# A change to a kernel

A Trainium2 kernel in Tile for eight cores. Each change is traced through the code before it is run; then its result is given, and at the end why.

## The inputs

From the reference program:

~~~python
D_MODEL = 1024
BATCH = 1
SEQ = 1024
DEPTH = 1
N_MEM = 256
D_MIX = D_MODEL
POOL_WIDTH = D_MIX // 4
POOL_WINDOWS = (2, 4, 8, 16)
POOL_GROUP = POOL_WIDTH // 4
CONV_WIDTH = D_MIX // 4
CONV_KSIZE = 31
NSA_WIDTH = D_MIX - POOL_WIDTH - CONV_WIDTH
HEAD_DIM = 64
N_HEADS = NSA_WIDTH // HEAD_DIM
N_KV = 2
Q_PER_KV = N_HEADS // N_KV
KV_WIDTH = N_KV * HEAD_DIM
CMP_LEN = 32
CMP_STRIDE = 16
CMP_HIDDEN = 256
SEL_BLOCK = 64
N_SELECT = 16
WINDOW = 512
Q_BLOCK = 128
N_BRANCH = 3
N_BUCKETS = 32
MAX_EXACT = 16
MAX_DISTANCE = 128
XA_HEADS = 4
XA_HEAD_DIM = D_MODEL // XA_HEADS
D_FF = 4 * D_MODEL
EPS = 1e-6
NEG_INF = -1e30
FORCE = 1e30
IN_SPLITS = (POOL_WIDTH, 2 * CONV_WIDTH, NSA_WIDTH, 6 * KV_WIDTH, N_HEADS * N_BRANCH)
D_IN = POOL_WIDTH + 2 * CONV_WIDTH + NSA_WIDTH + 6 * KV_WIDTH + N_HEADS * N_BRANCH
kernel_name = 'hybrid_pool_conformer_nsa_decoder'
~~~

The reference program's inputs, by name, type and shape, before any split over the cores:

~~~text
x: bfloat16 [1, 1024, 1024]
mem: bfloat16 [1, 256, 1024]
rel_bias: bfloat16 [32, 8]
mix_pre_g: bfloat16 [1, 1024]
mix_post_g: bfloat16 [1, 1024]
w_in: bfloat16 [1, 1024, 2072]
pool_w: bfloat16 [1, 4, 64, 64]
pool_scale: bfloat16 [1, 256]
conv_w: bfloat16 [1, 31, 256]
conv_b: bfloat16 [1, 256]
conv_ln_g: bfloat16 [1, 256]
conv_ln_b: bfloat16 [1, 256]
conv_pw: bfloat16 [1, 256, 256]
cmp_k_pos: bfloat16 [1, 32, 64]
cmp_k_w1: bfloat16 [1, 2048, 256]
cmp_k_w2: bfloat16 [1, 256, 64]
cmp_v_pos: bfloat16 [1, 32, 64]
cmp_v_w1: bfloat16 [1, 2048, 256]
cmp_v_w2: bfloat16 [1, 256, 64]
w_out: bfloat16 [1, 1024, 1024]
xa_pre_g: bfloat16 [1, 1024]
xa_post_g: bfloat16 [1, 1024]
mem_g: bfloat16 [1, 1024]
xa_wq: bfloat16 [1, 1024, 1024]
xa_wk: bfloat16 [1, 1024, 1024]
xa_wv: bfloat16 [1, 1024, 1024]
xa_wo: bfloat16 [1, 1024, 1024]
mlp_pre_g: bfloat16 [1, 1024]
mlp_post_g: bfloat16 [1, 1024]
mlp_w1: bfloat16 [1, 1024, 4096]
mlp_w2: bfloat16 [1, 4096, 1024]
~~~

## The kernel

This version passes the check below. Parts that the changes do not touch are left out, as marked.

~~~python
import contextlib
import itertools
import math
import numpy as np
import ml_dtypes
from concourse import bass, mybir
BF = mybir.dt.bfloat16
F32 = mybir.dt.float32
ACT = mybir.ActivationFunctionType
ALU = mybir.AluOpType
AX = mybir.AxisListType
NEG = -1e30
EPS = 1e-6
ALL8 = ("core_a", "core_b", "hbm")
def input_shard_spec():
    cols = (None, None, ALL8)
    head = ("core_a", "core_b")
    hcols = (None, None, head)
    return {"x": (None, ALL8, None), "xa_wq": hcols, "xa_wk": hcols, "xa_wv": hcols, "xa_wo": (None, head, None), "mem": (None, "hbm", None),
            "mlp_w1": cols, "mlp_w2": (None, ALL8, None)}
def _bucket(n):
    n = np.maximum(n, 0)
    nf = np.maximum(n, 1).astype(np.float32)
    large = 16 + (np.log(nf / np.float32(16)) / np.float32(math.log(128 / 16)) * np.float32(16)).astype(np.int32)
    return np.where(n < 16, n, np.minimum(large, 31))
def _onehot(dist):
    b = _bucket(dist)
    e = np.zeros((33,) + dist.shape, np.float32)
    for i in range(32):
        e[i] = (b == i)
    e[31] -= 1.0
    ok = dist >= 0
    e[:, ~ok] = 0.0
    e[32] = ~ok
    return e
def kernel(tc, ins, outs):
    nc = tc.nc
    bf16 = ml_dtypes.bfloat16
    P = 128
    GRP = [list(range(8))]
# ... lines 41 to 43 left out
    q = np.arange(128)
    m3 = np.where(q[None, :] > q[:, None], 0.0, NEG).astype(np.float32)
    c128 = np.concatenate([ident, anti, m3, swap], 1).astype(bf16)
    e_near = _onehot(255 - np.arange(384))
    e_cmp = _onehot(q[None, :] - 16 * np.arange(46, 63)[:, None] + 865).reshape(33, -1)
    c33 = np.concatenate([e_near, e_cmp], 1).astype(bf16)
    mtab = np.concatenate([np.full(896, NEG), np.zeros(1024)]).astype(np.float32).astype(bf16)
# ... lines 51 to 53 left out
    rbase = 1.0 / win
    rfirst = 1.0 / np.minimum(t1[None, :], win[:, None])
    rc_tab = np.stack([rfirst] + [np.repeat(rbase[:, None], 128, 1)] * 7)
    rc_tab = rc_tab.reshape(8, 2, 128, 128).transpose(0, 2, 1, 3).reshape(8, 128, 256).astype(np.float32)
    d_c128 = nc.inline_tensor(c128, name="kc128")
# ... lines 59 to 62 left out
    wrow = nc.dram_tensor("wrow", [8, 384], BF)
    g_ = lambda n: ins[n][0]
    x, mem, out = ins["x"][0], ins["mem"][0], outs[0][0]
    mm = nc.tensor.matmul
    tr = nc.tensor.transpose
    V, A, G, S = nc.vector, nc.scalar, nc.gpsimd, nc.sync
    with contextlib.ExitStack() as top:
        keep = top.enter_context(tc.sbuf_pool(name="keep", bufs=1))
        psH = top.enter_context(tc.psum_pool(name="psH", bufs=1))
        psO = top.enter_context(tc.psum_pool(name="psO", bufs=1))
        psGs = contextlib.ExitStack()
        psG = psGs.enter_context(tc.psum_pool(name="psG", bufs=2))
        psF = psGs.enter_context(tc.psum_pool(name="psF", bufs=2))
        G_ = lambda: psG.tile([P, 1024], F32, name="G")
        Hb = psH.tile([P, 1024], BF, name="H")
        turn = [0]
        def H_():
            turn[0] ^= 1
            return Hb[:, 512 * turn[0]:512 * turn[0] + 512]
        O_ = lambda: psO.tile([P, 512], F32, name="O")
        F_ = lambda: psF.tile([P, 512], F32, name="F")
        def FB_():
            return F_()[:].bitcast(BF)
        early = contextlib.ExitStack()
        ep = early.enter_context(tc.sbuf_pool(name="ep", bufs=1, side="right"))
        e2 = early.enter_context(tc.sbuf_pool(name="e2", bufs=2, side="right"))
        e3 = early.enter_context(tc.sbuf_pool(name="e3", bufs=3, side="right"))
        e4 = early.enter_context(tc.sbuf_pool(name="e4", bufs=4, side="right"))
        pws = contextlib.ExitStack()
        pw = pws.enter_context(tc.sbuf_pool(name="pw", bufs=1))
        xo = keep.tile([P, 1024], BF, name="xo")
        S.dma_start(out=xo[:], in_=x)
        gB = pw.tile([P, 1024], BF, name="gB")
        A.dma_start(out=gB[:], in_=ins["mix_pre_g"][0:1, :].broadcast_to([P, 1024]))
        cst = keep.tile([P, 512], BF, name="cst")
        A.dma_start(out=cst[:], in_=d_c128[:, :])
        I, J, M3, SW = (cst[:, 128 * i:128 * i + 128] for i in range(4))
        w_in = g_("w_in").rearrange("(k p) n -> p k n", p=P)
        win_t = pw.tile([P, 8, 2072], BF, name="win_t")
        def load_w(c0, c1, k0=0, k1=8):
            return S.dma_start(out=win_t[:, k0:k1, c0:c1], in_=w_in[:, k0:k1, c0:c1])
        rb = ep.tile([33, 8], BF, name="rb")
        e33 = pw.tile([33, 384 + 17 * 128], BF, name="e33")
        rbs = pw.tile([32, 8], BF, name="rbs")
# ... lines 107 to 110 left out
        vec = pw.tile([64, 128], BF, name="vec")
        vec2 = ep.tile([24, 128], BF, name="vec2")
        cw = g_("conv_w")
        S.dma_start(out=vec[0:62, :], in_=cw.rearrange("t (b c) -> b t c", b=2))
        PSC, G_XA, G_MEM, G_MLP = 62, 64, 72, 80
# ... lines 116 to 124 left out
        wz = keep.tile([P, 128], BF, name="wz")
        V.memset(wz[:], 0.0)
        nhalf = keep.tile([P, 1], F32, name="nhalf")
# ... lines 128 to 130 left out
        warm = ep.tile([P, 1], F32, name="warm")
        A.activation(warm[:], nhalf[:], ACT.Exp)
        def spin(n, pin=False):
            t = F_()
            for i in range(n):
                one = mm(t[:, 0:512].rearrange("p (a b) -> p a b", a=4), lhsT=wz[:, 0:128], rhs=wz[:].unsqueeze(1).broadcast_to([P, 4, 128]), start=True, stop=True)
                if pin and i == 0:
                    tc.keep_in_program_order(one)
        def zero(t2d):
            G.memset(t2d.bitcast(F32), 0.0)
        kvall = ep.tile([P, 15, 512], BF, name="kvall")
        callt = ep.tile([P, 15, 16], BF, name="callt")
        mallA = keep.tile([P, 8, 1024], BF, name="mallA")
        mallB = keep.tile([P, 8, 1024], BF, name="mallB")
        qpad = ep.tile([P, 8, 128], BF, name="qpad")
        hal = ep.tile([P, 9, 256], BF, name="hal")
        zero(hal[:, 0, :])
        kx = [ep.tile([P, 1728], BF, name=f"kx{g}") for g in range(2)]
# ... lines 149 to 153 left out
        biasc = ep.tile([P, 8, 64], BF, name="biasc")
        zero(biasc[:].rearrange("p a b -> p (a b)"))
        def rstd_of(ss, n, pool, name, parts=P):
            r = pool.tile([parts, 1], F32, name=name)
            G.tensor_scalar(r[:], ss, 1.0 / n, EPS, op0=ALU.mult, op1=ALU.add)
            G.tensor_tensor(r[:], r[:], nhalf[0:parts, :], op=ALU.pow)
            return r
        ssx = ep.tile([P, 1], F32, name="ssx")
        A.activation(G_()[:], xo[:], ACT.Square, accum_out=ssx[:])
        rx = rstd_of(ssx[:], 1024, ep, "rx")
        xn = gB
# ... lines 165 to 168 left out
        wsb = ep.tile([8, 384], BF, name="wsb")
        V.tensor_copy(wsb[:], bn[0:8, 0:384])
        S.dma_start(out=wrow[:, :], in_=wsb[:])
        near = ep.tile([P, 8, 256], BF, name="near")
        vecT = keep.tile([P, 88], F32, name="vecT")
        for i in range(2):
            V.tensor_scalar(xn[:, 512 * i:512 * i + 512], xn[:, 512 * i:512 * i + 512], rx[:], None, op0=ALU.mult)
        hT = ep.tile([P, 8, 160], BF, name="hT")
        for i in range(2):
# ... lines 178 to 182 left out
            if i == 0:
                V.tensor_copy(dst, src)
            else:
                A.copy(dst, src)
        c1 = contextlib.ExitStack()
        cc = c1.enter_context(tc.collective(replica_groups=GRP, shared_outs=[kvall[:, 7:15, :], hal[:, 1:9, :], callt[:, 7:15, :], mallA[:], mallB[:]], sems=5))
        def gather(dst, src, i):
            inc = cc.remote_dma_broadcast_einops(dst, src, remote_sem=cc.sems[i], repeat="R p f -> S p R f")
            cc.wait_inc(cc.sems[i], inc, acquire=[dst])
        hls = ep.tile([P, 256], BF, name="hls")
# ... lines 193 to 197 left out
        kvs = ep.tile([P, 512], BF, name="kvs")
        kv, vv_ = F_(), O_()
        for k in range(8):
            for s, c0 in enumerate((1536, 1792)):
# ... lines 202 to 206 left out
        mark = ep.tile([1, 1], F32, name="mark")
        with tc.manual_schedule(engines={mybir.EngineType.Pool}):
            gather(kvall[:, 7:15, :], kvs[:], 0)
            sent = G.memset(mark[:], 0.0)
# ... lines 211 to 213 left out
        bdp = [ep.tile([P, 128], BF, name=f"bdp{b}") for b in range(2)]
        for b in range(2):
            zero(bdp[b][:])
        onesr = ep.tile([1, 128], BF, name="onesr")
        G.memset(onesr[:], 2.0)
        def behind(one, other):
            tc.add_manual_dep(one.ins, other.ins.name, mybir.DependencyInfo(mybir.DependencyClass.NoSync, mybir.DependencyReason.DATA), reason="engine order")
            return one
        def after(dma, other):
            tc.add_manual_dep(dma.ins, other.ins.name, mybir.DependencyInfo(mybir.DependencyClass.Sync, mybir.DependencyReason.DATA), reason="queue order")
            return dma
# ... lines 225 to 228 left out
        posr = ep.tile([32, 128], BF, name="posr")
        wbuf = ep.tile([P, 8192], BF, name="wbuf")
        cw1 = [wbuf[:, 4096 * i:4096 * i + 4096].rearrange("p (c n) -> p c n", n=256) for i in range(2)]
        cw2 = [ep.tile([P, 2, 64], BF, name=f"cw2{i}") for i in range(2)]
        for i, n in enumerate(("k", "v")):
            S.dma_start(out=posr[16 * i:16 * i + 16, :], in_=g_(f"cmp_{n}_pos").rearrange("(a b) d -> a (b d)", b=2))
        for i, n in enumerate(("k", "v")):
            after(S.dma_start(out=cw1[i], in_=g_(f"cmp_{n}_w1").rearrange("(c p) n -> p c n", p=P)), sent)
            after(S.dma_start(out=cw2[i][:], in_=g_(f"cmp_{n}_w2").rearrange("(c p) n -> p c n", p=P)), sent)
        after(load_w(0, 768, 0, 4), sent)
        after(load_w(0, 768, 4, 8), sent)
        for i, n in enumerate(["xa_pre_g", "mem_g", "mlp_pre_g"]):
            after(S.dma_start(out=vec2[8 * i:8 * i + 8, :], in_=g_(n).rearrange("(a b) -> a b", b=128)), sent)
        rc = ep.tile([P, 2, 128], F32, name="rc")
        after(S.dma_start(out=rc[:].rearrange("p a b -> p (a b)"), in_=d_rc[bass.ds(pid, 1), :, :].rearrange("a p b -> p (a b)")), sent)
        pw_ = g_("pool_w")
        for b in range(2):
            after(S.dma_start(out=bdp[b][0:64, 0:64], in_=pw_[2 * b]), sent)
            after(S.dma_start(out=bdp[b][64:128, 64:128], in_=pw_[2 * b + 1]), sent)
        cb = ep.tile([1, 256], BF, name="cb")
        after(S.dma_start(out=cb[:], in_=ins["conv_b"][:, :]), sent)
        diag = ep.tile([P, 2, 31, 128], BF, name="diag")
        def tap(eng, i):
            b, t = divmod(i, 31)
            if eng is A:
                A.activation(diag[:, b, t, :], I, ACT.Copy, scale=vecT[:, i:i + 1])
            else:
                eng.tensor_scalar(diag[:, b, t, :], I, vecT[:, i:i + 1], None, op0=ALU.mult)
        oq = G_()
        for j in range(4):
            for k in range(8):
                for g in range(2):
                    c0 = 768 + 256 * g + 64 * j
                    mm(oq[64 * g:64 * g + 64, 128 * j:128 * j + 128], lhsT=win_t[:, k, c0:c0 + 64], rhs=hT[:, k, 32:160], start=(k == 0), stop=(k == 7))
        for k in range(8):
            mm(oq[:, 512:536], lhsT=hT[:, k, 32:160], rhs=win_t[:, k, 2048:2072], start=(k == 0), stop=(k == 7))
        bw = F_()
        for j in range(17):
            mm(bw[:, 8 * j:8 * j + 8], lhsT=e33[:, 384 + 128 * j:512 + 128 * j], rhs=rb[:, :], start=True, stop=True)
        V.tensor_copy(biasc[:, :, 47:64], bw[:, 0:136].rearrange("p (j h) -> p h j", h=8))
        A.mul(qpad[0:64, 0:4, :].rearrange("p a b -> p (a b)"), oq[0:64, 0:512], 0.125)
        V.tensor_scalar(qpad[64:128, 4:8, :].rearrange("p a b -> p (a b)"), oq[64:128, 0:512], 0.125, None, op0=ALU.mult)
        gate = ep.tile([P, 3, 8], F32, name="gate")
        A.activation(gate[:], oq[:, 512:536].rearrange("p (h b) -> p b h", b=3), ACT.Tanh, scale=0.5)
        V.tensor_scalar(gate[:], gate[:], 0.5, 0.5, op0=ALU.mult, op1=ALU.add)
        mixT = keep.tile([P, 8, 128], BF, name="mixT")
        hc = ep.tile([P, 2, 160], BF, name="hc")
        cs = ep.tile([P, 16], BF, name="cs")
        blk = ep.tile([P, 2, 16, 16], BF, name="blk")
        us = [ep.tile([P, 160], F32, name=f"u{b}") for b in range(2)]
        def compress_keys():
            okc, okw = F_(), F_()
            for i in range(2):
                for k in range(8):
                    mm(okc[:, 160 * i:160 * i + 160], lhsT=win_t[:, k, 1280 + 128 * i:1408 + 128 * i], rhs=hT[:, k, :], start=(k == 0), stop=(k == 7))
                if i == 0:
                    yield
            okc3 = okc[:, 0:320].rearrange("p (i t) -> p i t", i=2)
            kcT = ep.tile([P, 2, 160], BF, name="kcT")
            kp = ep.tile([P, 2, 2, 160], BF, name="kp")
            A.copy(kcT[:], okc3)
            behind(V.tensor_copy(kp[0:64, :, 0, :], okc3[0:64]), kw0)
            V.tensor_copy(kp[64:128, :, 1, 0:159], okc3[64:128, :, 1:160])
            yield
            mm(okw[:, 0:320], lhsT=SW, rhs=kcT[:].rearrange("p i t -> p (i t)"), start=True, stop=True)
            okw3 = okw[:, 0:320].rearrange("p (i t) -> p i t", i=2)
            A.copy(kp[0:64, :, 1, :], okw3[0:64])
            V.tensor_copy(kp[64:128, :, 0, 0:159], okw3[64:128, :, 1:160])
            yield
            tp = FB_()
            tr(tp[:, 0:32], posr[:, :], I[0:32, 0:32])
            posT = ep.tile([P, 32], BF, name="posT")
            behind(V.tensor_copy(posT[:], tp[:, 0:32]), kw0)
            for i in range(2):
                for c8 in range(2):
                    o_ = 16 + 16 * c8
                    for g in range(2):
                        src = kp[:, i, g, o_:o_ + 128].rearrange("p (b c h) -> p c b h", c=8, h=2)[:, :, :, 0]
                        V.tensor_tensor(blk[:, i, 8 * c8:8 * c8 + 8, 8 * g:8 * g + 8], src,
                                        posT[:, 16 * i + 8 * c8:16 * i + 8 * c8 + 8].unsqueeze(2).broadcast_to([P, 8, 8]), op=ALU.add)
            yield
        def projections():
            pu = F_()
            for b in range(2):
                for k in range(8):
                    mm(pu[:, 160 * b:160 * b + 160], lhsT=win_t[:, k, 128 * b:128 * b + 128], rhs=hT[:, k, :], start=(k == 0), stop=(k == 7))
                A.copy(us[b][:], pu[:, 160 * b:160 * b + 160])
                yield
            for b in range(2):
                pa = F_()
                for hf, c0 in enumerate((256 + 128 * b, 512 + 128 * b)):
                    for k in range(8):
                        mm(pa[:, 160 * hf:160 * hf + 160], lhsT=win_t[:, k, c0:c0 + 128], rhs=hT[:, k, :], start=(k == 0), stop=(k == 7))
                    if hf == 0:
                        yield
                tg = e2.tile([P, 160], F32, name="tg")
                A.activation(tg[:], pa[:, 160:320], ACT.Tanh, scale=0.5)
                V.scalar_tensor_tensor(hc[:, b, :], tg[:], 1.0, pa[:, 0:160], op0=ALU.add, op1=ALU.mult)
                yield
        def compress():
            oh = F_()
            for i in range(2):
                for hh in range(2):
                    c0 = 32 * i + 16 * hh
                    for c in range(16):
                        mm(oh[:, c0:c0 + 16], lhsT=cw1[i][:, c, 128 * hh:128 * hh + 128], rhs=blk[:, i, c, :], start=(c == 0), stop=(c == 15))
                    yield
            z = ep.tile([P, 64], F32, name="z")
            z2 = ep.tile([P, 64], F32, name="z2")
            V.tensor_copy(z[:], oh[:, 0:64])
            V.tensor_tensor(z2[:], z[:], z[:], op=ALU.mult)
            V.tensor_scalar(z2[:], z2[:], 0.044715, 1.0, op0=ALU.mult, op1=ALU.add)
            V.tensor_tensor(z2[:], z2[:], z[:], op=ALU.mult)
            A.activation(z2[:], z2[:], ACT.Tanh, scale=math.sqrt(2 / math.pi))
            yield
            hid = ep.tile([P, 64], BF, name="hid")
            V.scalar_tensor_tensor(hid[:], z2[:], 1.0, z[:], op0=ALU.add, op1=ALU.mult)
            yield
            o = F_()
            for i in range(2):
                for g in range(2):
                    for hh in range(2):
                        c0 = 32 * i + 16 * hh + 8 * g
                        mm(o[64 * g:64 * g + 64, 8 * i:8 * i + 8], lhsT=cw2[i][:, hh, :], rhs=hid[:, c0:c0 + 8], start=(hh == 0), stop=(hh == 1))
            A.mul(cs[:], o[:, 0:16], 0.5)
            gather(callt[:, 7:15, :], cs[:], 1)
            yield
        def pool_mix():
            dfs = []
            for b in range(2):
                s = [us[b]]
                for i in range(2 + 2 * b):
                    d = 1 << i
                    n = ep.tile([P, 160], F32, name=f"s{i}")
                    lo = (2 << i) - 1
                    V.tensor_tensor(n[:, lo:160], s[-1][:, lo:160], s[-1][:, lo - d:160 - d], op=ALU.add)
                    s.append(n)
                mean = e2.tile([P, 128], F32, name="mean")
                V.tensor_tensor(mean[0:64, :], s[-2][0:64, 32:160], rc[0:64, b, :], op=ALU.mult)
                V.tensor_tensor(mean[64:128, :], s[-1][64:128, 32:160], rc[64:128, b, :], op=ALU.mult)
                df = e2.tile([P, 128], BF, name="df")
                V.tensor_tensor(df[:], mean[:], us[b][:, 32:160], op=ALU.subtract)
                dfs.append(df)
                yield
            op_ = F_()
            for b in range(2):
                mm(op_[:, 128 * b:128 * b + 128], lhsT=bdp[b][:], rhs=dfs[b][:], start=True, stop=True)
                A.activation(mixT[:, b, :], op_[:, 128 * b:128 * b + 128], ACT.Copy, scale=vecT[:, PSC + b:PSC + b + 1])
            yield
        def conv_mix():
            for i in range(62):
                tap((V, A, V)[i % 3], i)
            yield
            ocv = F_()
            for b in range(2):
                for t in range(31):
                    mm(ocv[:, 128 * b:128 * b + 128], lhsT=hc[:, b, 2 + t:130 + t], rhs=diag[:, b, t, :], start=(t == 0), stop=False)
                    if t % 8 == 7:
                        yield
                mm(ocv[:, 128 * b:128 * b + 128], lhsT=onesr[:], rhs=cb[:, 128 * b:128 * b + 128], start=False, stop=True)
            st = ep.tile([P, 6], F32, name="st")
            mv = ep.tile([P, 2], F32, name="mv")
            V.bn_stats(st[:], ocv[:, 0:256])
            V.bn_aggr(mv[:], st[:])
            rl = ep.tile([P, 1], F32, name="rl")
            G.tensor_scalar(rl[:], mv[:, 1:2], 4.0 * EPS, None, op0=ALU.add)
            G.tensor_tensor(rl[:], rl[:], nhalf[:], op=ALU.pow)
            yield
            cv = e2.tile([P, 256], F32, name="cv")
            V.tensor_scalar(cv[:], ocv[:, 0:256], mv[:, 0:1], rl[:], op0=ALU.subtract, op1=ALU.mult)
            V.tensor_tensor(cv[:], cv[:], lng[:], op=ALU.mult)
            V.tensor_tensor(cv[:], cv[:], lnb[:], op=ALU.add)
            th2 = e2.tile([P, 256], F32, name="cv")
            A.activation(th2[:], cv[:], ACT.Tanh, scale=0.5)
            yield
            sl = ep.tile([P, 256], BF, name="sl")
            V.scalar_tensor_tensor(sl[:], th2[:], 1.0, cv[:], op0=ALU.add, op1=ALU.mult)
            yield
            tsl = FB_()
            for b in range(2):
                tr(tsl[:, 128 * b:128 * b + 128], sl[:, 128 * b:128 * b + 128], I)
            slT = ep.tile([P, 256], BF, name="slT")
            V.tensor_copy(slT[:], tsl[:, 0:256])
            yield
            opw = F_()
            for b in range(2):
                for k in range(2):
                    mm(opw[:, 128 * b:128 * b + 128], lhsT=pwt[:, k, 128 * b:128 * b + 128], rhs=slT[:, 128 * k:128 * k + 128], start=(k == 0), stop=(k == 1))
            A.mul(mixT[:, 2:4, :].rearrange("p a b -> p (a b)"), opw[:, 0:256], 0.5)
            yield
        mT = ep.tile([P, 8, 128], BF, name="mT")
        kvT = ep.tile([P, 2, 2, 128], BF, name="kvT")
        wqT = ep.tile([P, 2, 1024], BF, name="wqT")
        msA = mT
        msB = wqT[:, 0]
        memt = ep.tile([P, 1024], BF, name="memt")
        wkv = wbuf[:, 0:6144].rearrange("p (w k n) -> p w k n", w=3, k=8)
        woh = wbuf[:, 6144:8192].rearrange("p (k n) -> p k n", k=2)
        lng = ep.tile([P, 256], BF, name="lng")
        lnb = ep.tile([P, 256], BF, name="lnb")
        after(S.dma_start(out=lng[:], in_=ins["conv_ln_g"][0:1, :].broadcast_to([P, 256])), sent)
        after(S.dma_start(out=lnb[:], in_=ins["conv_ln_b"][0:1, :].broadcast_to([P, 256])), sent)
        pwt = ep.tile([P, 2, 256], BF, name="pwt")
        after(S.dma_start(out=pwt[:], in_=g_("conv_pw").rearrange("(k p) n -> p k n", p=P)), sent)
        after(S.dma_start(out=memt[:], in_=mem), sent)
        def memkv():
            for i, n in enumerate(("xa_wk", "xa_wv", "xa_wq")):
                S.dma_start(out=wkv[:, i], in_=g_(n).rearrange("(k p) n -> p k n", p=P))
            S.dma_start(out=woh, in_=g_("xa_wo").rearrange("(k p) n -> p k n", p=P))
            vt = FB_()
            tr(vt[:, 0:24], vec2[:, :], I[0:24, 0:24])
            V.tensor_copy(vecT[:, 64:88], vt[:, 0:24])
            ssm = e2.tile([P, 1], F32, name="ssm")
            A.activation(wqT[:, 0], memt[:], ACT.Square, accum_out=ssm[:])
            rm = rstd_of(ssm[:], 1024, e2, "rm")
            yield
            V.tensor_scalar(memt[:], memt[:], rm[:], None, op0=ALU.mult)
            for i in range(2):
                for hf in range(2):
                    t = FB_()
                    for k in range(4):
                        tr(t[:, 128 * k:128 * k + 128], wkv[:, 2, 4 * hf + k, 128 * i:128 * i + 128], I)
                    (A.copy if hf else V.tensor_copy)(wqT[:, i, 512 * hf:512 * hf + 512], t[:, 0:512])
                    yield
            for hf in range(2):
                t = FB_()
                for k in range(4):
                    kk = 4 * hf + k
                    tr(t[:, 128 * k:128 * k + 128], memt[:, 128 * kk:128 * kk + 128], I)
                V.tensor_tensor(mT[:, 4 * hf:4 * hf + 4, :], t[:, 0:512].rearrange("p (k t) -> p k t", k=4),
                                vecT[:, G_MEM + 4 * hf:G_MEM + 4 * hf + 4].unsqueeze(2).broadcast_to([P, 4, 128]), op=ALU.mult)
                yield
            for w in range(2):
                om = F_()
                for i in range(2):
                    for k in range(8):
                        mm(om[:, 128 * i:128 * i + 128], lhsT=wkv[:, w, k, 128 * i:128 * i + 128], rhs=mT[:, k, :], start=(k == 0), stop=(k == 7))
                A.copy(kvT[:, w].rearrange("p i t -> p (i t)"), om[:, 0:256])
                yield
            for hf in range(2):
                om = F_()
                for k in range(4):
                    kk = 4 * hf + k
                    for i in range(2):
                        mm(om[:, 128 * k:128 * k + 128], lhsT=wqT[:, i, 128 * kk:128 * kk + 128], rhs=kvT[:, 0, i, :], start=(i == 0), stop=(i == 1))
                V.tensor_tensor(msA[:, 4 * hf:4 * hf + 4, :], om[:].rearrange("p (k t) -> p k t", k=4),
                                vecT[:, G_XA + 4 * hf:G_XA + 4 * hf + 4].unsqueeze(2).broadcast_to([P, 4, 128]), op=ALU.mult)
                if hf == 0:
                    yield
            gather(mallA[:], msA[:].rearrange("p k t -> p (k t)"), 2)
            yield
            for n in range(2):
                om = F_()
                for i in range(2):
                    mm(om[:], lhsT=kvT[:, 1, i, :], rhs=woh[:, i, 512 * n:512 * n + 512], start=(i == 0), stop=(i == 1))
                (V.tensor_copy if n else A.copy)(msB[:, 512 * n:512 * n + 512], om[:])
                if n == 0:
                    yield
            gather(mallB[:], msB, 3)
            yield
        def wload(pool, ap):
            t = pool.tile([P, 4096], BF, name="w")
            v = t[:].rearrange("p (k n) -> p k n", k=ap.shape[1])
            S.dma_start(out=v, in_=ap)
            return v
        def wload2(n, pool):
            v = g_(n).rearrange("(k p) n -> p k n", p=P)
            return [wload(pool, v[:, 4 * i:4 * i + 4, :]) for i in range(2)]
        gpost = []
        def load_post(n):
            t = keep.tile([P, 1024], BF, name=n)
            after(S.dma_start(out=t[:], in_=ins[n][0:1, :].broadcast_to([P, 1024])), sent)
            gpost.append(t)
        load_post("mix_post_g")
        def drain(g):
            for _ in g:
                pass
        V.tensor_copy(hT[:, :, 0:32], hal[:, bass.ds(pidv, 1), :].rearrange("p a (k t) -> p (a k) t", t=32))
        vs = ep.tile([P, 8, 128], BF, name="vs")
        vw = ep.tile([P, 5, 128], BF, name="vw")
        def rel(eng, idx, dst, p0, p1, c0, first, n):
            return (eng.copy if eng is A else eng.tensor_copy)(dst, kvall[p0:p1, bass.ds(idx + first, n), c0:c0 + 128])
        for g, eng, idx in ((0, V, pidv), (1, G, pidg)):
            r = slice(64 * g, 64 * g + 64)
            rel(eng, idx, kf[g][r, :].rearrange("p (a b) -> p a b", b=128), 64 * g, 64 * g + 64, 0, 0, 8)
            last = rel(eng, idx, kw[g][r, :].rearrange("p (a b) -> p a b", b=128), 64 * g, 64 * g + 64, 128, 3, 5)
            if g == 0:
                kw0 = last
                rel(A, pida, vs[:], 0, 128, 256, 0, 8)
                rel(A, pida, vw[:], 0, 128, 384, 3, 5)
        spin(18, pin=True)
        drain(compress_keys())
        negm = ep.tile([P, 3, 8], F32, name="negm")
        sums = ep.tile([P, 3, 8], F32, name="sums")
        rcp = ep.tile([P, 3, 8], F32, name="rcp")
        onat = ep.tile([P, 512], BF, name="onat")
        O = O_()
        ocs = ep.tile([P, 512], F32, name="ocs")
        class Unit:
            def __init__(self, h, br):
                self.h, self.br = h, br
                self.lo, self.hi = (0, 1024) if br == 0 else (128, 768)
                self.n = (self.hi - self.lo) // 128
            def score(self):
                h, g = self.h, self.h // 4
                s = self.s = G_()
                for _ in range(self.spins):
                    mm(s[:, 0:512].rearrange("p (a b) -> p a b", a=4), lhsT=wz[:, 0:128], rhs=wz[:].unsqueeze(1).broadcast_to([P, 4, 128]), start=True, stop=True)
                if self.br == 0:
                    mm(s[:, 0:512], lhsT=qpad[:, h, :], rhs=kf[g][:, 0:512], start=True, stop=True)
                    mm(s[:, 512:1024], lhsT=qpad[:, h, :], rhs=kf[g][:, 512:1024], start=True, stop=False)
                    self.scored = mm(s[:, 768:1024], lhsT=J, rhs=near[:, h, :], start=False, stop=True)
                else:
                    mm(s[:, 128:512], lhsT=qpad[:, h, :], rhs=kw[g][:, 0:384], start=True, stop=False)
                    mm(s[:, 128:256], lhsT=I, rhs=M3, start=False, stop=True)
                    mm(s[:, 512:768], lhsT=qpad[:, h, :], rhs=kw[g][:, 384:640], start=True, stop=False)
                    self.scored = mm(s[:, 512:768], lhsT=J, rhs=near[:, h, :], start=False, stop=True)
            def rowmax(self):
                self.maxed = V.tensor_reduce(negm[:, 1 + self.br, self.h:self.h + 1], self.s[:, self.lo:self.hi], axis=AX.X, op=ALU.max, negate=True)
            def exp(self):
                b, h = 1 + self.br, self.h
                self.p = e4.tile([P, 1024], BF, name="p")
                A.activation(self.p[:, 0:128 * self.n], self.s[:, self.lo:self.hi], ACT.Exp, bias=negm[:, b, h:h + 1], accum_out=sums[:, b, h:h + 1])
            def recip(self):
                b, h = 1 + self.br, self.h
                one = V.reciprocal(rcp[:, b, h:h + 1], sums[:, b, h:h + 1])
                if self.next:
                    behind(one, self.next.maxed)
            def scale(self):
                b, h = 1 + self.br, self.h
                p = self.p[:, 0:128 * self.n]
                G.tensor_scalar(p, p, rcp[:, b, h:h + 1], gate[:, b, h:h + 1], op0=ALU.mult, op1=ALU.mult)
            def transposes(self):
                self.pt = e3.tile([P, 1024], BF, name="pt")
                ahead = self.next.next.next if self.next and self.next.next else None
                for r in range(self.n):
                    one = tr(Hb[:, 128 * r:128 * r + 128], self.p[:, 128 * r:128 * r + 128], I)
                    if ahead and r == 0:
                        behind(one, ahead.scored)
                c = 512 if self.br == 0 else 256
                V.tensor_copy(self.pt[:, 0:c], Hb[:, 0:c])
                A.copy(self.pt[:, c:128 * self.n], Hb[:, c:128 * self.n])
            def pv(self):
                if self.br == 0:
                    return
                h, g = self.h, self.h // 4
                for u, vv in ((self.full, vs), (self, vw)):
                    for r in range(u.n):
                        mm(O[:, 64 * h:64 * h + 64], lhsT=u.pt[:, 128 * r:128 * r + 128], rhs=vv[:, r, 64 * g:64 * g + 64],
                           start=(u.br == 0 and r == 0), stop=(u.br == 1 and r == u.n - 1))
        class CmpUnit:
            def score(self):
                for g in range(2):
                    V.tensor_copy(kc[g][64 * g:64 * g + 64, :].rearrange("p (a b) -> p a b", b=8), callt[64 * g:64 * g + 64, bass.ds(pidv, 8), 0:8])
                vcr = ep.tile([P, 64], BF, name="vcr")
                V.tensor_copy(vcr[:].rearrange("p (a b) -> p a b", b=8), callt[:, bass.ds(pidv, 8), 8:16])
                t = H_()
                self.vc = ep.tile([P, 128], BF, name="vc")
                for hf in range(2):
                    tr(t[64 * hf:64 * hf + 64, 0:128], vcr[:], I)
                V.tensor_copy(self.vc[:], t[:, 0:128])
                s = self.s = F_()
                for h in range(8):
                    mm(s[:, 64 * h:64 * h + 64], lhsT=qpad[:, h, :], rhs=kc[h // 4][:, :], start=(h == 0), stop=False)
                mm(s[:, 0:512], lhsT=I, rhs=biasc[:].rearrange("p h j -> p (h j)"), start=False, stop=True)
            def rowmax(self):
                s3 = self.s[:, 0:512].rearrange("p (h j) -> p h j", j=64)
                m = ep.tile([P, 8], F32, name="mc")
                V.tensor_reduce(m[:], s3, axis=AX.X, op=ALU.max)
                V.tensor_scalar(m[:], m[:], -1e20, None, op0=ALU.max)
                self.sc = ep.tile([P, 8, 64], F32, name="sc")
                V.tensor_tensor(self.sc[:], s3, m[:].unsqueeze(2).broadcast_to([P, 8, 64]), op=ALU.subtract)
            def exp(self):
                self.p = ep.tile([P, 8, 64], BF, name="pc")
                A.activation(self.p[:], self.sc[:], ACT.Exp)
            def recip(self):
                V.tensor_reduce(sums[:, 0, :], self.p[:], axis=AX.X, op=ALU.add)
                V.tensor_scalar(sums[:, 0, :], sums[:, 0, :], 1e-30, None, op0=ALU.max)
                V.reciprocal(rcp[:, 0, :], sums[:, 0, :])
            def scale(self):
                G.tensor_tensor(rcp[:, 0, :], rcp[:, 0, :], gate[:, 0, :], op=ALU.mult)
                G.tensor_tensor(self.p[:], self.p[:], rcp[:, 0, :].unsqueeze(2).broadcast_to([P, 8, 64]), op=ALU.mult)
            def transposes(self):
                t = H_()
                p2 = self.p[:].rearrange("p h j -> p (h j)")
                for i in range(4):
                    tr(t[:, 128 * i:128 * i + 128], p2[:, 128 * i:128 * i + 128], I)
                self.pt = ep.tile([P, 512], BF, name="pct")
                V.tensor_copy(self.pt[:], t[:])
            def pv(self):
                o = [F_(), F_()]
                for h in range(8):
                    r = slice(64 * (h % 2), 64 * (h % 2) + 64)
                    c0 = 64 * (h // 2)
                    mm(o[h % 2][:, c0:c0 + 64], lhsT=self.pt[r, 128 * (h // 2):128 * (h // 2) + 128], rhs=self.vc[r, 64 * (h // 4):64 * (h // 4) + 64], start=True, stop=True)
                for hf in range(2):
                    A.copy(ocs[:].rearrange("p (a b d) -> p b a d", b=2, d=64)[:, hf], o[hf][:, 0:256].rearrange("p (a d) -> p a d", d=64))
        def half_out(g):
            V.tensor_tensor(onat[:, 256 * g:256 * g + 256], O[:, 256 * g:256 * g + 256], ocs[:, 256 * g:256 * g + 256], op=ALU.add)
            tt = H_()
            for i in range(2):
                tr(tt[:, 128 * i:128 * i + 128], onat[:, 256 * g + 128 * i:256 * g + 128 * i + 128], I)
            V.tensor_copy(mixT[:, 4 + 2 * g:6 + 2 * g, :].rearrange("p a b -> p (a b)"), tt[:, 0:256])
        units = [Unit(h, br) for h in range(8) for br in range(2)]
        for f, w in zip(units[0::2], units[1::2]):
            w.full = f
        for i, u in enumerate(units):
            u.next = units[i + 1] if i + 1 < len(units) else None
            u.spins = 3 if i < 3 else 2 if i > 11 else 0
        units.append(CmpUnit())
        NU = len(units)
        def alternate(*gens):
            live = list(gens)
            while live:
                for g in list(live):
                    try:
                        yield next(g)
                    except StopIteration:
                        live.remove(g)
        filler = itertools.chain(compress(), projections(), alternate(itertools.chain(pool_mix(), conv_mix()), memkv()))
        steps = [0, 0, 0, 1, 1, 2, 1, 1, 1, 1, 2] + [3] * 20
        with tc.manual_schedule(engines={mybir.EngineType.PE}):
            for i in range(NU + 5):
                at = lambda d: units[i - d] if 0 <= i - d < NU else None
                if at(0):
                    at(0).score()
                if at(3):
                    at(3).recip()
                    at(3).scale()
                if at(1):
                    at(1).rowmax()
                if at(2):
                    at(2).exp()
                if at(4):
                    at(4).transposes()
                if at(5):
                    at(5).pv()
                for _ in range(steps[i]):
                    next(filler, None)
            drain(filler)
        pws.close()
        wp = top.enter_context(tc.sbuf_pool(name="wp", bufs=2, reuse_waits="tile"))
        wout = wload2("w_out", wp)
        load_post("xa_post_g")
        half_out(0)
        half_out(1)
        c1.close()
        early.close()
        lp = top.enter_context(tc.sbuf_pool(name="lp", bufs=1, side="right", reuse_waits="tile"))
        lp2 = top.enter_context(tc.sbuf_pool(name="lp2", bufs=2, side="right", reuse_waits="tile"))
        load_post("mlp_post_g")
        w1s = wload(lp, g_("mlp_w1").rearrange("(k p) n -> p k n", p=P))
        w2t = lp.tile([P, 4096], BF, name="w2")
        w2s = w2t[:].rearrange("p (k n) -> p k n", k=4)
        S.dma_start(out=w2s, in_=g_("mlp_w2").rearrange("(k p) n -> p k n", p=P))
        psGs.close()
        psM = top.enter_context(tc.psum_pool(name="psM", bufs=6, reuse_waits="tile"))
        M_ = lambda: psM.tile([P, 512], F32, name="M")
        MB_ = lambda: M_()[:].bitcast(BF)
        def spin(n, lhsT, rhs):
            t = M_()
            for _ in range(n):
                mm(t[:], lhsT=lhsT, rhs=rhs, start=True, stop=True)
        def postnorm(s, g, res, name):
            jk = lp2.tile([P, 1024], BF, name="jk")
            ss = lp.tile([P, 2], F32, name="ss" + name)
            yg = lp2.tile([P, 1024], F32, name="yg")
            for i in range(2):
                c = slice(512 * i, 512 * i + 512)
                A.activation(jk[:, c], s[i][:], ACT.Square, scale=1.0 / 32, accum_out=ss[:, i:i + 1])
                V.tensor_tensor(yg[:, c], s[i][:], g[:, c], op=ALU.mult)
            r = lp.tile([P, 1], F32, name="r" + name)
            G.tensor_scalar(r[:], ss[:, 0:1], ss[:, 1:2], EPS, op0=ALU.add, op1=ALU.add)
            G.tensor_tensor(r[:], r[:], nhalf[:], op=ALU.pow)
            xb = lp.tile([P, 1024], BF, name="xb" + name)
# ... lines 704 to 707 left out
        def prestd(xf, name):
            jk = lp2.tile([P, 1024], BF, name="jk")
            ss = lp.tile([P, 1], F32, name="pss" + name)
            A.activation(jk[:], xf[:], ACT.Square, accum_out=ss[:])
            return rstd_of(ss[:], 1024, lp, "pr" + name)
        def transposes(xb, dst_of):
            for hf in range(2):
                t = MB_()
                for k in range(4):
                    kk = 4 * hf + k
                    tr(t[:, 128 * k:128 * k + 128], xb[:, 128 * kk:128 * kk + 128], I)
                for i, cp in enumerate((V.tensor_copy, A.copy)):
                    kk = 4 * hf + 2 * i
                    dst, view = dst_of(kk)
                    cp(dst, view(t[:, 256 * i:256 * i + 256]))
# ... lines 723 to 730 left out
        xT = lp.tile([P, 8, 128], BF, name="xT")
        transposes(xb, lambda k: (xT[:, k:k + 2, :].rearrange("p k t -> p (k t)"), lambda a: a))
        xs = [M_(), M_()]
        def xa_score(n, k):
            mm(xs[n][:].rearrange("p (r t) -> p r t", r=4), lhsT=xT[:, k, :], rhs=mallA[:, 4 * n:4 * n + 4, 128 * k:128 * k + 128], start=(k == 0), stop=(k == 7))
# ... lines 736 to 742 left out
        x1 = lp.tile([P, 1024], F32, name="x1")
        V.scalar_tensor_tensor(x1[:], yg[:], r[:], xo[:], op0=ALU.mult, op1=ALU.add)
        rq = prestd(x1, "a")
        nrq = lp.tile([P, 1], F32, name="nrq")
        G.tensor_scalar(nrq[:], rq[:], -1.0 / 16, None, op0=ALU.mult)
        G.tensor_scalar(rq[:], rq[:], 1.0 / 16, None, op0=ALU.mult)
        mx = lp.tile([P, 4], F32, name="mx")
        sx = lp.tile([P, 4], F32, name="sx")
        px = lp.tile([P, 1024], BF, name="px")
        pxT = lp.tile([P, 1024], BF, name="pxT")
        y = []
        def xa_soft(h):
            s = xs[h // 2][:, 256 * (h % 2):256 * (h % 2) + 256]
            c = slice(256 * h, 256 * h + 256)
            V.tensor_reduce(mx[:, h:h + 1], s, axis=AX.X, op=ALU.max)
            V.tensor_tensor(mx[:, h:h + 1], mx[:, h:h + 1], nrq[:], op=ALU.mult)
            A.activation(px[:, c], s, ACT.Exp, bias=mx[:, h:h + 1], scale=rq[:], accum_out=sx[:, h:h + 1])
        def xa_norm(h):
            c = slice(256 * h, 256 * h + 256)
            V.reciprocal(sx[:, h:h + 1], sx[:, h:h + 1])
            V.tensor_scalar(px[:, c], px[:, c], sx[:, h:h + 1], None, op0=ALU.mult)
            t = MB_()
            for i in range(2):
                tr(t[:, 128 * i:128 * i + 128], px[:, 256 * h + 128 * i:256 * h + 128 * i + 128], I)
            V.tensor_copy(pxT[:, c], t[:, 0:256])
        def xa_out(h):
            if h == 0:
                y.extend([O_(), M_()])
            for k in (2 * h, 2 * h + 1):
                for n in range(2):
                    mm(y[n][:], lhsT=pxT[:, 128 * k:128 * k + 128], rhs=mallB[:, k, 512 * n:512 * n + 512], start=(k == 0), stop=(k == 7))
# ... lines 774 to 781 left out
        for k in range(8):
            (V, G)[k % 2].tensor_scalar(w1s[:, k, :], w1s[:, k, :], vecT[:, G_MLP + k:G_MLP + k + 1], None, op0=ALU.mult)
        NQ = 4
        TC = P // NQ
        xT2 = lp.tile([P, NQ, 8, TC], BF, name="xT2")
        transposes(xb, lambda k: (xT2[:, :, k:k + 2, :], lambda a: a.rearrange("p (k q t) -> p q k t", k=2, q=NQ)))
        spin(10, pxT[:, 896:1024], mallB[:, 7, 0:512])
        xall = [lp.tile([P, 8, 8, TC], BF, name=f"xall{q}") for q in range(NQ)]
        yin = [lp.tile([P, 8, 8, TC], BF, name=f"yin{q}") for q in range(NQ)]
        oallt = lp.tile([P, 8, 1024], BF, name="oallt")
        xo3 = lp.tile([P, 1024], BF, name="xo3")
        gp2 = gpost[2]
        x2 = lp.tile([P, 1024], F32, name="x2")
        def mlp(cc):
# ... lines 796 to 799 left out
            def hidden(q):
                h = lp2.tile([P, 4, 8 * TC], BF, name="hid")
                for i in range(2):
                    s = M_()
                    for j in range(2):
                        for k in range(8):
                            c0 = 256 * i + 128 * j
                            mm(s[:, 256 * j:256 * j + 256], lhsT=w1s[:, k, c0:c0 + 128], rhs=xall[q][:, :, k, :], start=(k == 0), stop=(k == 7))
                    rr = lp2.tile([P, 512], F32, name="rr")
                    A.activation(rr[:], s[:], ACT.Relu)
                    V.tensor_tensor(h[:, 2 * i:2 * i + 2, :].rearrange("p a b -> p (a b)"), rr[:], rr[:], op=ALU.mult)
                return h
            def partial(q, h):
                ys = lp2.tile([P, 8, 8, TC], BF, name="ys")
                for c2 in range(4):
# ... lines 815 to 821 left out
                    if c2 % 2:
                        A.copy(dst, src)
                    else:
                        V.tensor_copy(dst, src)
                inc = cc.remote_dma_broadcast_einops(yin[q][:].rearrange("p r c t -> p r (c t)"), ys[:].rearrange("p r c t -> p r (c t)"),
                                                     remote_sem=cc.sems[NQ + q], rearrange="R p S f -> S p R f")
                cc.wait_inc(cc.sems[NQ + q], inc, acquire=[yin[q][:]])
            def reduce(q, t):
                rows = slice(TC * q, TC * q + TC)
                o = M_()
                for r_ in range(8):
                    mm(o[:, 0:256], lhsT=I, rhs=yin[q][:, r_].rearrange("p c t -> p (c t)"), start=(r_ == 0), stop=(r_ == 7))
                yr = lp2.tile([P, 256], BF, name="yr")
                V.tensor_copy(yr[:], o[:, 0:256])
                for ct in range(8):
                    c0 = 128 * (ct % 4)
                    tr(t[ct // 4][rows, c0:c0 + 128], yr[:, TC * ct:TC * ct + TC], I)
            def finish(q0, q1, t, i):
                rows = slice(TC * q0, TC * q1)
                jk = lp2.tile([P, 1024], BF, name="jk")
                ss = lp2.tile([P, 2], F32, name="ssq")
                yg = lp2.tile([P, 1024], F32, name="yg")
                for hf in range(2):
                    for eng, h in ((A, hf), (V, 1 - hf)):
                        cs_ = slice(512 * h, 512 * h + 512)
                        src = t[h][rows, 0:512]
                        if eng is A:
                            A.activation(jk[rows, cs_], src, ACT.Square, scale=1.0 / 32, accum_out=ss[rows, h:h + 1])
                        else:
                            V.tensor_tensor(yg[rows, cs_], src, gp2[rows, cs_], op=ALU.mult)
                r = lp2.tile([P, 1], F32, name="rfin")
# ... lines 853 to 860 left out
            jk = lp2.tile([P, 1024], BF, name="jk")
            ms2 = lp.tile([P, 1], F32, name="ms2")
            A.activation(jk[:], x2[:], ACT.Square, scale=1.0 / 32, accum_out=ms2[:])
            er4 = lp.tile([P, 1], F32, name="er4")
            G.tensor_scalar(ms2[:], ms2[:], EPS, None, op0=ALU.add)
            G.tensor_tensor(er4[:], ms2[:], ms2[:], op=ALU.mult)
            G.tensor_scalar(er4[:], er4[:], EPS, None, op0=ALU.mult)
            h1 = hidden(1)
            partial(0, h0)
# ... lines 870 to 884 left out
            finish(3, 4, tC, 2)
        with tc.collective(replica_groups=GRP, shared_outs=[t_[:] for t_ in xall + yin] + [oallt[:]], sems=2 * NQ + 3) as cc2:
            mlp(cc2)
~~~

## The check

Each version is built for the chip and then run in the instruction-level simulator with its race detector on. The run must end, and the outputs must be finite and agree with the reference within bounds. A version can fail by a data race, a semaphore race, a deadlock, NaN or inf, wrong values, a read of memory that it has not written, or a refusal by the build. The simulator fills memory that was never written with NaN and refuses most reads of bytes that still belong to an earlier tile. Tile gives a tile its slot at its first write; tiles of one tag take their slots in the order in which the code first writes them, while other ready work may be reordered; a deadlock over slots is found when the kernel is built.

## Change 1, to the kernel above

~~~diff
--- before.py
+++ after.py
@@ -254,6 +254,8 @@
                 A.activation(diag[:, b, t, :], I, ACT.Copy, scale=vecT[:, i:i + 1])
             else:
                 eng.tensor_scalar(diag[:, b, t, :], I, vecT[:, i:i + 1], None, op0=ALU.mult)
+        for i in range(62):
+            tap((V, A, V)[i % 3], i)
         oq = G_()
         for j in range(4):
             for k in range(8):
@@ -287,7 +289,7 @@
             kcT = ep.tile([P, 2, 160], BF, name="kcT")
             kp = ep.tile([P, 2, 2, 160], BF, name="kp")
             A.copy(kcT[:], okc3)
-            behind(V.tensor_copy(kp[0:64, :, 0, :], okc3[0:64]), kw0)
+            V.tensor_copy(kp[0:64, :, 0, :], okc3[0:64])
             V.tensor_copy(kp[64:128, :, 1, 0:159], okc3[64:128, :, 1:160])
             yield
             mm(okw[:, 0:320], lhsT=SW, rhs=kcT[:].rearrange("p i t -> p (i t)"), start=True, stop=True)
@@ -298,7 +300,7 @@
             tp = FB_()
             tr(tp[:, 0:32], posr[:, :], I[0:32, 0:32])
             posT = ep.tile([P, 32], BF, name="posT")
-            behind(V.tensor_copy(posT[:], tp[:, 0:32]), kw0)
+            V.tensor_copy(posT[:], tp[:, 0:32])
             for i in range(2):
                 for c8 in range(2):
                     o_ = 16 + 16 * c8
@@ -376,9 +378,6 @@
                 A.activation(mixT[:, b, :], op_[:, 128 * b:128 * b + 128], ACT.Copy, scale=vecT[:, PSC + b:PSC + b + 1])
             yield
         def conv_mix():
-            for i in range(62):
-                tap((V, A, V)[i % 3], i)
-            yield
             ocv = F_()
             for b in range(2):
                 for t in range(31):
@@ -503,6 +502,8 @@
         def drain(g):
             for _ in g:
                 pass
+        region = contextlib.ExitStack()
+        region.enter_context(tc.manual_schedule(engines={mybir.EngineType.PE, mybir.EngineType.DVE}))
         V.tensor_copy(hT[:, :, 0:32], hal[:, bass.ds(pidv, 1), :].rearrange("p a (k t) -> p (a k) t", t=32))
         vs = ep.tile([P, 8, 128], BF, name="vs")
         vw = ep.tile([P, 5, 128], BF, name="vw")
@@ -517,7 +518,9 @@
                 rel(A, pida, vs[:], 0, 128, 256, 0, 8)
                 rel(A, pida, vw[:], 0, 128, 384, 3, 5)
         spin(18, pin=True)
-        drain(compress_keys())
+        ck = compress_keys()
+        next(ck)
+        next(ck)
         negm = ep.tile([P, 3, 8], F32, name="negm")
         sums = ep.tile([P, 3, 8], F32, name="sums")
         rcp = ep.tile([P, 3, 8], F32, name="rcp")
@@ -587,7 +590,7 @@
                 for hf in range(2):
                     tr(t[64 * hf:64 * hf + 64, 0:128], vcr[:], I)
                 V.tensor_copy(self.vc[:], t[:, 0:128])
-                s = self.s = F_()
+                s = self.s = G_()
                 for h in range(8):
                     mm(s[:, 64 * h:64 * h + 64], lhsT=qpad[:, h, :], rhs=kc[h // 4][:, :], start=(h == 0), stop=False)
                 mm(s[:, 0:512], lhsT=I, rhs=biasc[:].rearrange("p h j -> p (h j)"), start=False, stop=True)
@@ -616,7 +619,8 @@
                 self.pt = ep.tile([P, 512], BF, name="pct")
                 V.tensor_copy(self.pt[:], t[:])
             def pv(self):
-                o = [F_(), F_()]
+                o2 = G_()
+                o = [o2[:, 0:512], o2[:, 512:1024]]
                 for h in range(8):
                     r = slice(64 * (h % 2), 64 * (h % 2) + 64)
                     c0 = 64 * (h // 2)
@@ -645,27 +649,27 @@
                         yield next(g)
                     except StopIteration:
                         live.remove(g)
-        filler = itertools.chain(compress(), projections(), alternate(itertools.chain(pool_mix(), conv_mix()), memkv()))
-        steps = [0, 0, 0, 1, 1, 2, 1, 1, 1, 1, 2] + [3] * 20
-        with tc.manual_schedule(engines={mybir.EngineType.PE}):
-            for i in range(NU + 5):
-                at = lambda d: units[i - d] if 0 <= i - d < NU else None
-                if at(0):
-                    at(0).score()
-                if at(3):
-                    at(3).recip()
-                    at(3).scale()
-                if at(1):
-                    at(1).rowmax()
-                if at(2):
-                    at(2).exp()
-                if at(4):
-                    at(4).transposes()
-                if at(5):
-                    at(5).pv()
-                for _ in range(steps[i]):
-                    next(filler, None)
-            drain(filler)
+        filler = itertools.chain(ck, compress(), projections(), alternate(itertools.chain(pool_mix(), conv_mix()), memkv()))
+        steps = [0, 1, 1, 1, 1, 2, 1, 1, 1, 1, 2] + [3] * 20
+        for i in range(NU + 5):
+            at = lambda d: units[i - d] if 0 <= i - d < NU else None
+            if at(0):
+                at(0).score()
+            if at(3):
+                at(3).recip()
+                at(3).scale()
+            if at(1):
+                at(1).rowmax()
+            if at(2):
+                at(2).exp()
+            if at(4):
+                at(4).transposes()
+            if at(5):
+                at(5).pv()
+            for _ in range(steps[i]):
+                next(filler, None)
+        drain(filler)
+        region.close()
         pws.close()
         wp = top.enter_context(tc.sbuf_pool(name="wp", bufs=2, reuse_waits="tile"))
         wout = wload2("w_out", wp)
~~~

### Trace

1. Hunks in order.
 - The 62 `tap` calls move from `conv_mix` to just after `def tap`, before `oq`. They touch `diag`, `I` and `vecT[:, 0:62]`.
 - Two `behind(..., kw0)` edges go, on the first `kp` copy and on the `posT` copy.
 - `conv_mix` loses the tap loop and one `yield`.
 - `region` opens with `manual_schedule` for PE and DVE, before the `hT` halo copy.
 - `drain(compress_keys())` becomes two `next(ck)`.
 - `CmpUnit.score` takes `s` from `G_` in place of `F_`, and `CmpUnit.pv` takes one `G_` split into two 512-column halves.
 - The filler chain starts with `ck`, `steps` gains 1 at indices 1 and 2, and the unit loop runs inside `region`, closed after `drain(filler)`.

2. Early taps: are `diag`, `I` and `vecT` ready? `diag` is created a few lines above. `I` is a slice of `cst`, loaded at the top. The only printed writer of `vecT` is `memkv`, at columns 64:88. Columns 0:62 must be written in left-out lines. Every left-out group up to "lines 225 to 228" precedes `def tap`, and the next group starts at line 704, after the old readers. So the writer is emitted before the new place. The tap reads do not overlap columns 64:88. Operands are SBUF on ACT and DVE, with a [P,1] scale, as before. All 62 slices (b, t from 0,0 to 1,30) are written before `hc[...] @ diag` reads them.

3. Dropped `behind` edges: do they carry data? Each was a `NoSync` engine-order edge behind the DVE copy into `kw[0]`. The `kp` copy depends on `okc`, and `posT` on `tp`, through tracked accesses. In the DVE-ordered region the `kw[0]` copy is also written first. No wait is lost.

4. Split of `compress_keys`. The first `next` issues the i=0 half of `okc`. The second issues i=1, `kcT` and two `kp` copies, then yields. Filler step i=1 does `okw` and the other two `kp` copies, and i=2 does `tp`, `posT` and `blk`. At i=3, `ck` ends and `compress` starts, as in the old list. `blk` is thus written before `compress` reads it. `win_t` is still alive, since `pws.close()` comes later. `hT[:, :, 0:32]` is written by the first line of the region, before `okc` reads all 160 columns.

5. When is `callt` sent? `compress` has 4+1+1+1 = 7 yields. Steps from i=3 are 1,1,2,1,1,1, which make 7 by i=8, so `gather(callt...)` is emitted by i=8. `CmpUnit.score` reads `callt` at i=16. A core's send needs nothing from that read, so DVE holding for remote data at i=16 forms no ring across cores.

6. Can ordered DVE and ordered PE deadlock over G slots? An operation depends on earlier-emitted ones, except where a slot waits for an accessor emitted later. G has two slots. `score(i)` needs the slot of unit i-2, freed by `exp(i-2)`, emitted later in the same trip.
 - i=2: `score(2)` waits for `exp(0)` on ACT, which waits for `rowmax(0)`, emitted at i=1. Ahead of it on DVE are the `kp` copies and earlier work, with PE sources before `score(2)`. ACT is outside the region's engine set, so `exp(0)` may precede other ACT work.
 - i=9: `exp(7)` needs `rowmax(7)` from i=8. Ahead on DVE are `recip(5)`, needing `exp(5)`, and fillers of i=7, all with PE sources before `score(9)`.
 - i=16: `CmpUnit.score` runs DVE copies of `kc` and `vcr`, PE transposes into `Hb`, the DVE copy to `vc`, then matmuls into `s`, which wait for `exp(14)`. `rowmax(14)` was emitted at i=15, so it is ahead of the `vc` copy. The transposes precede the blocked matmuls on PE. No cycle.
 - i=21: `o2` takes unit 15's slot. `exp(15)` is emitted at i=17. Closed.

7. F slots, two of them. Order: spin's tile, `okc`, `okw`, `tp`, `oh`, `o`, `pu`, `pa`, `pa`, then the alternating part. `okw` is created early but first written at i=1, with no F tile between. `okw` replaces the spin tile, which has no reader; `tp` replaces `okc`, whose readers are emitted already. In the alternating part the long holder is `ocv`, from its first matmul to the `cv` operation. Meanwhile `memkv` uses the other slot, and each of its tiles is read before the next `yield`. `tsl` and `opw` come after the last `ocv` reader. Moving CmpUnit off F removes three F claims that could meet `ocv`. No cycle.

8. Other slots. `p` has four: `exp(i-2)` reuses unit i-6, whose last reader, `transposes(i-6)`, is at trip i-2. `pt` has three: the tile of unit i-4 reuses that of i-7, read by `pv` at trip i-1 or i-2. `s0` with one slot is reused for b=1 after its b=0 readers. All precede in emission.

9. Remaining manual edges. `recip(u)`, emitted at u+3, goes behind `rowmax(u+1)` from u+2. `transposes(u)`, at u+4, goes behind `score(u+3)`. Both agree with the written order.

10. CmpUnit in G. A G tile is 1024 fp32 = 4 KiB, two banks. `s` uses columns 0:512, one bank; h=0 has `start=True`, the other heads overwrite clear columns, and the bias accumulates over 0:512. Is `pv` safe, as `r` alternates between row halves? The Trainium skill's PSUM page says different row tiles may not use one bank at once. Here h%2=0 writes `o2[:, 0:512]` and h%2=1 `o2[:, 512:1024]`, so each row half has its own bank. The last head, h=7, uses column 512+192. Each is a lone `start=True` matmul, so cleared bits cost nothing. `o[hf][:, 0:256]` covers exactly the written columns, so no NaN is read. Banks total 4+2+1+1 = 8, unchanged.

11. `spin(18, pin=True)` now calls `tc.keep_in_program_order(one)` inside a region that orders PE. It asks for written order too, so nothing in the lines contradicts it; the Trainium skill does not say how the builder treats such a request inside a region. Left-out parts of `finish`, `mlp`, `partial` and `postnorm` are untouched.

12. Names: `kw0` remains assigned, without readers. The new loop variable `i` ends at 61 and is reset before use; `at` sees the unit loop's `i`, while generators have their own.

13. Weighing: no race, unwritten read or slot ring appears. The riskiest new access is `CmpUnit.pv` writing two row halves into one tile, closed by `o = [o2[:, 0:512], o2[:, 512:1024]]`, one bank each. The main residual risk is a slot cycle under ordered DVE, closed by step 6. The forecast is a pass.

Verdict before the run: it passes the check (chance of passing: 82 in 100).

### Result

The version passed the check.

## Why change 1 passed

A near version deadlocked:

~~~text
concourse.bass_interp.DeadlockException: Deadlock detected!
Tile F_1197 (needed by I-1198, InstMatmult from kernel.py::456) is waiting for a slot of tag 'F' (without tag= or offset=, a tile's tag is its name) of pool 'psF' (bufs=2); all of that tag's slots are held by F_1071, F_1142.
If the tiles on a line above must be live at the same time, raise bufs= for their tag or give some of them another tag.
Core 0, ins I-1199, InstMatmult from kernel.py::456 deadlocked waiting for instruction I-1198, InstMatmult from kernel.py::456 to start in instruction I-1199
[cut]
~~~

From that version to this one:

~~~diff
--- before.py
+++ after.py
@@ -591,5 +591,5 @@
                     tr(t[64 * hf:64 * hf + 64, 0:128], vcr[:], I)
                 V.tensor_copy(self.vc[:], t[:, 0:128])
-                s = self.s = F_()
+                s = self.s = G_()
                 for h in range(8):
                     mm(s[:, 64 * h:64 * h + 64], lhsT=qpad[:, h, :], rhs=kc[h // 4][:, :], start=(h == 0), stop=False)
@@ -620,5 +620,6 @@
                 V.tensor_copy(self.pt[:], t[:])
             def pv(self):
-                o = [F_(), F_()]
+                o2 = G_()
+                o = [o2[:, 0:512], o2[:, 512:1024]]
                 for h in range(8):
                     r = slice(64 * (h % 2), 64 * (h % 2) + 64)
~~~

The place where it could break is the tag `F` (two slots) once DVE is kept in written order. Recounting `steps`, `ocv` is first written at trip 14, and its last reader, `V.tensor_scalar(cv[:], ocv[:, 0:256], ...)`, is emitted at trip 18, so it holds one slot across trip 16.

At trip 16 `CmpUnit.score` runs, and the filler then emits `memkv`'s second batch of `memt` transposes, which needs an `F` tile. `s = self.s = G_()` leaves the second slot free.

With `s = self.s = F_()`, `s` is read only by `rowmax`, at trip 17. The DVE read of the transposes into `mT` is written before that `rowmax`, so it must run first; the transposes need a slot that `rowmax` frees. That is a ring.

The message names F_1197 waiting, F_1071 and F_1142 holding. Counting lines puts 456 at those transposes. Counting one number for each tile and instruction in written order puts `s` 71 after `ocv` and the waiting tile 55 after `s`, as in the three names, so the holders are `ocv` and `s`.

The deciding rule, from the code and the message: a slot must not wait for a reader that an ordered engine places after the waiter's own reader. Before the change only PE was ordered, so DVE could run `rowmax` earlier.

On a chip. No chip run of this version is shown, and a pass in the simulator leaves that open.

The trace in hindsight. The forecast was right. Step 7 decided it: `ocv` is the long holder, and moving CmpUnit off `F` leaves `memkv` the other slot. Its words "removes three F claims that could meet `ocv`" are false: only `s`, at trip 16, meets it. The two output tiles of `CmpUnit.pv` belong to trip 21, after the last `ocv` reader of trip 18. The step also did not trace the ring through ordered DVE, where `rowmax` stands behind `memkv`'s read.

Step 2 rested on left-out lines for the writer of `vecT[:, 0:62]`, and step 11 left the program-order request inside the region open; the pass settles both for the checker.

To carry over. When an engine is put under a written order, list for each two-slot PSUM tag the tiles live in each trip, and check that no waiting tile's own reader stands ahead, on that engine, of the read that frees its slot.
